# Transformer trunk layer: conv, attention, gating, gated FFN, norms

A Trainium2 kernel in Tile, and a series of changes to it. Each change is traced through the code, then its result is given.

The kernel loads 512 tokens of 2048 features into 16 tiles, transposes them into `hT` as high and low F32R halves, and forms every product with a streamed weight with three matmuls in `mm3`. Weights stream through `wchunk`: a sync DMA fills `raw`, and `split` writes `whi` on ScalarE and `wlo` on VectorE. A convolution branch, sixteen attention heads with running sums of softplus, and a spatial gating branch each end in `finish`, which normalises a tile into `Yn`. The result goes through `w_out` and is added to `x1`; a gated FFN with a three-tap convolution then updates `x1` in groups of four feature tiles, and a last norm writes the output. Intermediate tiles share 38 `s2k` slots, PSUM is divided into four `mm` and four `zz` banks, and Tile orders all engines from the recorded tile accesses.

## The inputs

The reference program's inputs, by name, type and shape:

~~~text
x: float32 [1, 512, 2048]
mix_norm: float32 [1, 2048]
w_in: float32 [1, 2048, 5120]
conv_w: float32 [1, 31, 512]
conv_b: float32 [1, 512]
conv_ln_g: float32 [1, 512]
conv_ln_b: float32 [1, 512]
sg_v_norm: float32 [1, 512]
sg_w: float32 [1, 4, 128, 128]
sg_b: float32 [1, 4, 128]
merge_norm: float32 [1, 2048]
w_out: float32 [1, 2048, 2048]
ffn_norm: float32 [1, 2048]
w_gate: float32 [1, 2048, 5632]
w_up: float32 [1, 2048, 5632]
ffn_conv_w: float32 [1, 3, 5632]
ffn_conv_b: float32 [1, 5632]
w_down: float32 [1, 5632, 2048]
final_norm: float32 [2048]
~~~

## The kernel

This version passes the check below.

~~~python
from contextlib import ExitStack
import concourse.bass as bass
import concourse.tile as tile
from concourse import mybir
from concourse.masks import make_identity
from concourse._compat import with_exitstack
F32 = mybir.dt.float32
F32R = mybir.dt.float32r
AF = mybir.ActivationFunctionType
ALU = mybir.AluOpType
P = 128
S = 512
D = 2048
KT = D // P
NT = S // P
DFF = 5632
NF = DFF // P
SBW = 1024
O_K, O_V, O_CV, O_SG = 1024, 2048, 3072, 4096
CVW = 512
SGW = 512
TAPS = 31
EPS = 1e-6
@with_exitstack
def trunk_kernel(
    ctx: ExitStack,
    tc: tile.TileContext,
    x, mix_norm, w_in, conv_w, conv_b, conv_ln_g, conv_ln_b, sg_v_norm, sg_w, sg_b,
    merge_norm, w_out, ffn_norm, w_gate, w_up, ffn_conv_w, ffn_conv_b, w_down, final_norm,
    out,
):
    nc = tc.nc
    x, out = x[0], out[0]
    w_in, w_out, w_gate, w_up, w_down = w_in[0], w_out[0], w_gate[0], w_up[0], w_down[0]
    const = ctx.enter_context(tc.tile_pool(name="const", bufs=1))
    act = ctx.enter_context(tc.tile_pool(name="act", bufs=32))
    wp = ctx.enter_context(tc.tile_pool(name="wp", bufs=3))
    sb = ctx.enter_context(tc.tile_pool(name="sb", bufs=1))
    psum = ctx.enter_context(tc.tile_pool(name="psum", bufs=1, space=bass.MemoryType.PSUM))
    NS2K = 38
    def s2k(name, dt=F32):
        return sb.tile([P, S], dt, tag="s2k", bufs=NS2K, name=name)
    def mm(name):
        return psum.tile([P, S], F32, tag="mm", bufs=4, name=name)
    def zz(name):
        return psum.tile([P, S], F32, tag="zz", bufs=4, name=name)
    def act_tile(name):
        return act.tile([P, S], F32R, tag="act", name=name)
    ident = const.tile([P, P], F32, name="ident")
    make_identity(nc, ident)
    rows_a = const.tile([64, P], F32, name="rows_a")
    for i, (v, n) in enumerate(((mix_norm, 16), (merge_norm, 16), (ffn_norm, 16))):
        nc.scalar.dma_start(out=rows_a[16 * i : 16 * i + n, :], in_=v[0].rearrange("(k p) -> k p", p=P))
    for i, v in enumerate((conv_b, conv_ln_g, conv_ln_b, sg_v_norm)):
        nc.scalar.dma_start(out=rows_a[48 + 4 * i : 52 + 4 * i, :], in_=v[0].rearrange("(k p) -> k p", p=P))
    xblk = []
    for b in range(4):
        t = [s2k(f"x_{b}_{tt}") for tt in range(NT)]
        for tt in range(NT):
            nc.sync.dma_start(out=t[tt], in_=x[tt * P : (tt + 1) * P, b * S : (b + 1) * S])
        xblk.append(t)
    rows_c = const.tile([TAPS * 4, P], F32, name="rows_c")
    nc.scalar.dma_start(out=rows_c, in_=conv_w[0].rearrange("k (c p) -> (k c) p", p=P))
    rows_f = [const.tile([2 * NF, P], F32, name=f"rows_f{i}") for i in range(2)]
    nc.scalar.dma_start(out=rows_f[0], in_=ffn_conv_w[0, 0:2].rearrange("k (c p) -> (k c) p", p=P))
    nc.scalar.dma_start(out=rows_f[1][0:NF, :], in_=ffn_conv_w[0, 2].rearrange("(c p) -> c p", p=P))
    nc.scalar.dma_start(out=rows_f[1][NF : 2 * NF, :], in_=ffn_conv_b[0].rearrange("(c p) -> c p", p=P))
    sgb = const.tile([P, SGW], F32, name="sgb")
    nc.scalar.dma_start(out=sgb, in_=sg_b[0].rearrange("h i -> (h i)").partition_broadcast(P))
    def columns(rows, n, name):
        ps = zz(f"ps_{name}")
        nc.tensor.transpose(out=ps[:, 0:n], in_=rows, identity=ident[0:n, 0:n])
        t = const.tile([P, n], F32, name=name)
        nc.vector.tensor_copy(t, ps[:, 0:n])
        return t
    cols_a = columns(rows_a, 64, "cols_a")
    def gcol(i):
        return cols_a[:, i : i + 1]
    ones_f = const.tile([P, P], F32, name="ones_f")
    nc.gpsimd.memset(ones_f, 1.0)
    neghalf = const.tile([P, 1], F32, name="neghalf")
    nc.gpsimd.memset(neghalf, -0.5)
    ones128 = const.tile([P, P], F32, name="ones128")
    nc.gpsimd.memset(ones128, 1.0 / 128)
    ones64 = const.tile([P, P], F32, name="ones64")
    nc.gpsimd.memset(ones64, 0.0)
    nc.gpsimd.memset(ones64[0:64, 0:64], 1.0 / 64)
    nc.gpsimd.memset(ones64[64:128, 64:128], 1.0 / 64)
    tri_f = const.tile([P, P], F32, name="tri_f")
    nc.gpsimd.memset(tri_f, -1.0)
    nc.gpsimd.affine_select(
        out=tri_f, in_=tri_f, pattern=[[-1, P]], base=0, channel_multiplier=1,
        compare_op=ALU.is_ge, fill=0.0,
    )
    tri = const.tile([P, P], F32R, name="tri")
    nc.gpsimd.tensor_copy(tri, tri_f)
    negones = const.tile([P, P], F32R, name="negones")
    nc.gpsimd.tensor_scalar_mul(negones, ones_f, -1.0)
    def rsqrt_(t):
        nc.gpsimd.tensor_tensor(out=t, in0=t, in1=neghalf.to_broadcast(list(t.shape)), op=ALU.pow)
    def split(hi, lo, src, eng_hi=None, eng_lo=None):
        if eng_hi is None:
            nc.scalar.copy(hi, src)
        else:
            eng_hi.tensor_copy(hi, src)
        (eng_lo or nc.vector).tensor_tensor(out=lo, in0=src, in1=hi.bitcast(F32), op=ALU.subtract)
    last_load = [None]
    def wchunk(src, k0, nk, c0, ncol):
        raw = wp.tile([P, nk, ncol], F32, tag="raw", bufs=3, name="w_raw")
        last_load[0] = nc.sync.dma_start(
            out=raw, in_=src[k0 * P : (k0 + nk) * P, c0 : c0 + ncol].rearrange("(k p) c -> p k c", p=P)
        )
        hi = wp.tile([P, nk, ncol], F32R, tag="whi", bufs=3, name="w_hi")
        lo = wp.tile([P, nk, ncol], F32R, tag="wlo", bufs=2, name="w_lo")
        split(hi, lo, raw)
        return hi, lo
    def mm3(o, lh, ll, rh, rl, first, last):
        nc.tensor.matmul(o, lhsT=lh, rhs=rh, start=first, stop=False, skip_group_check=True)
        nc.tensor.matmul(o, lhsT=lh, rhs=rl, start=False, stop=False, skip_group_check=True)
        return nc.tensor.matmul(o, lhsT=ll, rhs=rh, start=False, stop=last, skip_group_check=True)
    def proj_t(src, c0, h):
        banks = [mm("pt") for _ in range(2)]
        for kq in range(KT // 4):
            hi, lo = wchunk(src, 4 * kq, 4, c0, 256)
            for kk in range(4):
                kt = 4 * kq + kk
                for m in range(2):
                    cs = slice(m * P, (m + 1) * P)
                    mm3(banks[m], hi[:, kk, cs], lo[:, kk, cs], h[kt][0], h[kt][1], kt == 0, kt == KT - 1)
        return banks
    def proj_n(src, c0, h):
        banks = [mm("pn") for _ in range(2)]
        for kq in range(KT // 4):
            hi, lo = wchunk(src, 4 * kq, 4, c0, 256)
            for kk in range(4):
                kt = 4 * kq + kk
                for tt in range(NT):
                    ts_ = slice(tt * P, (tt + 1) * P)
                    half = (tt % 2) * 256
                    mm3(
                        banks[tt // 2][:, half : half + 256],
                        h[kt][0][:, ts_], h[kt][1][:, ts_], hi[:, kk, :], lo[:, kk, :],
                        kt == 0 and tt % 2 == 0, kt == KT - 1,
                    )
        return banks
    def token_stats(parts, name):
        rs = const.tile([P, NT], F32, name=f"rstd_{name}")
        for tt in range(NT):
            acc = const.tile([P, 4], F32, name=f"ssq_{name}{tt}")
            for b in range(4):
                junk = s2k("junk")
                nc.scalar.activation(junk, parts[b][tt], AF.Square, accum_out=acc[:, b : b + 1])
            nc.gpsimd.tensor_tensor(out=acc[:, 0:2], in0=acc[:, 0:2], in1=acc[:, 2:4], op=ALU.add)
            nc.gpsimd.tensor_tensor(out=acc[:, 0:1], in0=acc[:, 0:1], in1=acc[:, 1:2], op=ALU.add)
            nc.gpsimd.tensor_scalar(
                out=rs[:, tt : tt + 1], in0=acc[:, 0:1], scalar1=1.0 / D, scalar2=EPS, op0=ALU.mult, op1=ALU.add
            )
            rsqrt_(rs[:, tt : tt + 1])
        return rs
    def token_row(rs, name):
        ps = zz("ps_row")
        for tt in range(NT):
            dg = sb.tile([P, P], F32, tag="diag", bufs=2, name="diag")
            nc.gpsimd.tensor_scalar_mul(dg, ident, rs[:, tt : tt + 1])
            nc.tensor.matmul(ps[:, tt * P : (tt + 1) * P], lhsT=ones_f, rhs=dg, start=True, stop=True)
        r = const.tile([P, S], F32, name=f"row_{name}")
        nc.vector.tensor_copy(r, ps)
        return r
    def load_transposed(parts, b, tag_fn, g0):
        res = []
        for c in range(4):
            ps = tag_fn("ps_tr")
            for tt in range(NT):
                nc.tensor.transpose(
                    out=ps[:, tt * P : (tt + 1) * P], in_=parts[tt][:, c * P : (c + 1) * P], identity=ident
                )
            hi, lo = act_tile("hT_hi"), act_tile("hT_lo")
            g = gcol(g0 + 4 * b + c)
            nc.scalar.activation(hi, ps, AF.Copy, scale=g)
            nc.vector.scalar_tensor_tensor(
                out=lo, in0=ps, scalar=g, in1=hi.bitcast(F32), op0=ALU.mult, op1=ALU.subtract
            )
            res.append((hi, lo))
        return res
    hT = []
    for b in range(4):
        hT += load_transposed(xblk[b], b, mm if b % 2 == 0 else zz, 0)
    rstd1 = token_stats(xblk, "x")
    row1 = token_row(rstd1, "x")
    cols_c = columns(rows_c, TAPS * 4, "cols_c")
    cols_f = [columns(rows_f[i], 2 * NF, f"cols_f{i}") for i in range(2)]
    Yn = [None] * KT
    def finish(kt, Y, ones):
        sq = s2k("sq")
        nc.scalar.activation(sq, Y, AF.Square)
        ss = zz("ss")
        nc.tensor.matmul(ss, lhsT=ones, rhs=sq, start=True, stop=True)
        nc.vector.tensor_scalar_add(sq, ss, EPS)
        rsqrt_(sq)
        Yn[kt] = s2k("Yn")
        nc.vector.scalar_tensor_tensor(
            out=Yn[kt], in0=Y, scalar=gcol(16 + kt), in1=sq, op0=ALU.mult, op1=ALU.mult
        )
    def conv_tile(ct, a, s):
        h = a
        nc.gpsimd.tensor_tensor(out=h, in0=a, in1=s, op=ALU.mult)
        acc = s2k("cv_acc")
        def tap(k):
            return cols_c[:, 4 * k + ct : 4 * k + ct + 1]
        nc.vector.tensor_scalar(
            out=acc, in0=h, scalar1=tap(TAPS - 1), scalar2=gcol(48 + ct), op0=ALU.mult, op1=ALU.add
        )
        for k in range(TAPS - 2, -1, -1):
            sh = TAPS - 1 - k
            nc.vector.scalar_tensor_tensor(
                out=acc[:, sh:S], in0=h[:, 0 : S - sh], scalar=tap(k), in1=acc[:, sh:S], op0=ALU.mult, op1=ALU.add
            )
        mu = zz("mu")
        nc.tensor.matmul(mu, lhsT=ones64, rhs=acc, start=True, stop=True)
        nc.vector.tensor_tensor(out=acc, in0=acc, in1=mu, op=ALU.subtract)
        sq = s2k("cv_sq")
        nc.scalar.activation(sq, acc, AF.Square)
        var = zz("var")
        nc.tensor.matmul(var, lhsT=ones64, rhs=sq, start=True, stop=True)
        nc.vector.tensor_scalar_add(sq, var, EPS)
        rsqrt_(sq)
        nc.gpsimd.tensor_tensor(out=acc, in0=acc, in1=sq, op=ALU.mult)
        Y = s2k("cv_y")
        nc.scalar.activation(Y, acc, AF.Silu, bias=gcol(56 + ct), scale=gcol(52 + ct))
        finish(8 + ct, Y, ones64)
    for half in range(2):
        av = proj_t(w_in, O_CV + 256 * half, hT)
        a_sb = []
        for m in range(2):
            t = s2k("cv_a")
            nc.vector.tensor_tensor(out=t, in0=av[m], in1=row1, op=ALU.mult)
            a_sb.append(t)
        gv = proj_t(w_in, O_CV + CVW + 256 * half, hT)
        for m in range(2):
            t = s2k("cv_g")
            nc.vector.tensor_tensor(out=t, in0=gv[m], in1=row1, op=ALU.mult)
            nc.scalar.activation(t, t, AF.Sigmoid)
            conv_tile(2 * half + m, a_sb[m], t)
    def project_v(g):
        banks = proj_n(w_in, O_V + 256 * g, hT)
        tiles = []
        for tt in range(NT):
            vf = sb.tile([P, 256], F32, tag="vf", bufs=2, name="vf")
            src = banks[tt // 2][:, (tt % 2) * 256 : (tt % 2) * 256 + 256]
            nc.scalar.activation(vf, src, AF.Copy, scale=rstd1[:, tt : tt + 1])
            v = sb.tile([P, 4, 2, 64], F32R, tag="v", bufs=8, name="v")
            vfr = vf.rearrange("p (h d) -> p h d", h=4)
            nc.scalar.copy(v[:, :, 0, :], vfr)
            nc.vector.tensor_tensor(out=v[:, :, 1, :], in0=vfr, in1=v[:, :, 0, :].bitcast(F32), op=ALU.subtract)
            tiles.append(v)
        return tiles
    def project_q(g):
        banks = proj_t(w_in, 256 * g, hT)
        res = []
        for m in range(2):
            f = s2k("q_f")
            nc.vector.scalar_tensor_tensor(
                out=f, in0=banks[m], scalar=0.125, in1=row1, op0=ALU.mult, op1=ALU.mult
            )
            for i in range(2):
                a, b = slice(64 * i, 64 * i + 64), slice(64 - 64 * i, 128 - 64 * i)
                qt = s2k("qt", F32R)
                nc.scalar.copy(qt[a, :], f[a, :])
                nc.vector.tensor_tensor(out=qt[b, :], in0=f[a, :], in1=qt[a, :].bitcast(F32), op=ALU.subtract)
                res.append(qt)
        return res
    def project_k(g):
        banks = proj_t(w_in, O_K + 256 * g, hT)
        res = []
        for m in range(2):
            f = s2k("k_f")
            nc.vector.tensor_tensor(out=f, in0=banks[m], in1=row1, op=ALU.mult)
            for i in range(2):
                a, b = slice(64 * i, 64 * i + 64), slice(64 - 64 * i, 128 - 64 * i)
                k1, k2 = s2k("k1", F32R), s2k("k2", F32R)
                nc.scalar.copy(k1[a, :], f[a, :])
                nc.vector.tensor_tensor(out=k2[a, :], in0=f[a, :], in1=k1[a, :].bitcast(F32), op=ALU.subtract)
                nc.gpsimd.tensor_copy(k1[b, :], k1[a, :].bitcast(F32))
                nc.gpsimd.tensor_copy(k2[b, :], k2[a, :].bitcast(F32))
                res.append((k1, k2))
        return res
    def causal(t, c0, n):
        v = t[:, c0 : c0 + n * P].rearrange("p (n c) -> p n c", n=n)
        nc.gpsimd.affine_select(
            out=v, in_=v, pattern=[[0, n], [1, P]], base=0, channel_multiplier=-1,
            compare_op=ALU.is_gt, fill=0.0,
        )
    def attend(h, qt, k1, k2, v, ypair):
        hh = h % 2
        av = zz("av")
        sps = {}
        for bank in ("C", "B", "A"):
            z = zz("z_" + bank)
            segs = {"C": ((3, 0, 256), (2, 256, 256)), "B": ((1, 0, 128),), "A": ((0, 0, 0),)}[bank]
            lo_c, hi_c = {"C": (128, 512), "B": (0, 384), "A": (0, 512)}[bank]
            real = slice(lo_c, hi_c)
            for n, (j, c, t0) in enumerate(segs):
                ks = slice(j * P, (j + 1) * P)
                o = z[:, c : c + S - t0]
                nc.tensor.matmul(o, lhsT=k1[:, ks], rhs=qt[:, t0:S], start=n == 0, stop=False, skip_group_check=True)
                nc.tensor.matmul(o, lhsT=k2[:, ks], rhs=qt[:, t0:S], start=False, stop=False, skip_group_check=True)
            e = s2k("e")
            nc.scalar.activation(e[:, real], z[:, real], AF.Abs)
            nc.scalar.activation(e[:, real], e[:, real], AF.Exp, scale=-1.0)
            nc.scalar.activation(e[:, real], e[:, real], AF.Ln, bias=1.0)
            nc.vector.scalar_tensor_tensor(
                out=e[:, real], in0=z[:, real], scalar=0.0, in1=e[:, real], op0=ALU.max, op1=ALU.add
            )
            causal(e, lo_c, 2 if bank == "C" else 1)
            sh, sl = s2k("sp_hi", F32R), s2k("sp_lo", F32R)
            if bank == "C":
                nc.gpsimd.memset(sh[:, 0:P].bitcast(F32), 0.0)
                nc.gpsimd.memset(sl[:, 0:P].bitcast(F32), 0.0)
            split(sh[:, real], sl[:, real], e[:, real])
            for part in (sh, sl):
                for j, c, t0 in segs:
                    w = S - t0
                    nc.tensor.matmul(
                        z[:, c : c + w], lhsT=tri, rhs=part[:, c : c + w], start=False, stop=False,
                        skip_group_check=True,
                    )
            for pi in range(2):
                if bank == "C":
                    offs = ((256, 256, sh if pi == 0 else sl, 0),)
                else:
                    c3 = {"B": 128, "A": 256}[bank]
                    offs = ((c3, 256, sps["C"][pi], 0), (c3, 256, sps["C"][pi], 256))
                    if bank == "A":
                        offs += ((128, 384, sps["B"][pi], 0),)
                for c, w, src, sc in offs:
                    nc.tensor.matmul(
                        z[:, c : c + w], lhsT=negones, rhs=src[:, sc : sc + w], start=False, stop=False,
                        skip_group_check=True,
                    )
            sps[bank] = (sh, sl)
            wt = s2k("w")
            nc.scalar.activation(wt[:, real], z[:, real], AF.Exp)
            causal(wt, lo_c, 2 if bank == "C" else 1)
            wh, wl = s2k("wt_hi", F32R), s2k("wt_lo", F32R)
            if bank == "C":
                nc.gpsimd.memset(wh[:, 0:P].bitcast(F32), 0.0)
                nc.gpsimd.memset(wl[:, 0:P].bitcast(F32), 0.0)
            split(wh[:, real], wl[:, real], wt[:, real], eng_hi=nc.gpsimd)
            for pi, part in enumerate((wh, wl)):
                for n, (j, c, t0) in enumerate(segs):
                    nc.tensor.matmul(
                        av[:, t0:S], lhsT=v[j][:, h % 4].rearrange("p a d -> p (a d)"), rhs=part[:, c : c + S - t0],
                        start=bank == "C" and n == 0 and pi == 0, stop=False, skip_group_check=True,
                    )
        a, b = slice(64 * hh, 64 * hh + 64), slice(64 - 64 * hh, 128 - 64 * hh)
        nc.scalar.copy(ypair[a, :], av[b, :])
        nc.vector.tensor_tensor(out=ypair[a, :], in0=ypair[a, :], in1=av[a, :], op=ALU.add)
    def attend_group(g, q, k, v):
        for pr in range(2):
            ypair = s2k("ypair")
            for i in range(2):
                hl = 2 * pr + i
                attend(4 * g + hl, q[hl], k[hl][0], k[hl][1], v, ypair)
            finish(2 * g + pr, ypair, ones64)
    prev = None
    for g in range(4):
        v = project_v(g)
        q = project_q(g)
        k = project_k(g)
        attend_group(g, q, k, v)
    wst = const.tile([P, 4, P], F32, name="wst")
    wraw = s2k("wraw")
    nc.sync.dma_start(out=wraw.rearrange("p (h j) -> p h j", h=4), in_=sg_w[0].rearrange("h i j -> i h j"))
    ps = zz("ps_ws")
    for h in range(4):
        nc.tensor.transpose(out=ps[:, h * P : (h + 1) * P], in_=wraw[:, h * P : (h + 1) * P], identity=ident)
    nc.vector.tensor_copy(wst, ps.rearrange("p (h i) -> p h i", h=4))
    nc.gpsimd.memset(wst[64:128, :, 0:64], 0.0)
    uT = []
    for half in range(2):
        banks = proj_t(w_in, O_SG + 256 * half, hT)
        for m in range(2):
            t = s2k("sg_u")
            nc.vector.tensor_tensor(out=t, in0=banks[m], in1=row1, op=ALU.mult)
            nc.scalar.activation(t, t, AF.Gelu_apprx_tanh)
            uT.append(t)
    vn = [s2k("sg_v") for _ in range(NT)]
    for half in range(2):
        banks = proj_n(w_in, O_SG + SGW + 256 * half, hT)
        for tt in range(NT):
            dst = vn[tt][:, 256 * half : 256 * half + 256]
            src = banks[tt // 2][:, (tt % 2) * 256 : (tt % 2) * 256 + 256]
            nc.scalar.activation(dst, src, AF.Gelu_apprx_tanh, scale=rstd1[:, tt : tt + 1])
            st = sb.tile([P, 2], F32, tag="sgst", bufs=4, name="sgst")
            for i in range(2):
                junk = sb.tile([P, P], F32, tag="sgj", bufs=2, name="sgj")
                nc.scalar.activation(junk, dst[:, i * P : (i + 1) * P], AF.Square, accum_out=st[:, i : i + 1])
            nc.gpsimd.tensor_scalar(out=st, in0=st, scalar1=1.0 / P, scalar2=EPS, op0=ALU.mult, op1=ALU.add)
            rsqrt_(st)
            for i in range(2):
                sl = dst[:, i * P : (i + 1) * P]
                nc.gpsimd.tensor_scalar_mul(sl, sl, st[:, i : i + 1])
        for i in range(2):
            h = 2 * half + i
            mx = zz("mixed")
            for n in range(NT):
                nc.tensor.matmul(
                    mx[:, n * P : (n + 1) * P], lhsT=vn[n][:, h * P : (h + 1) * P], rhs=wst[:, h, :],
                    start=True, stop=True,
                )
            Y = s2k("sg_y")
            nc.vector.scalar_tensor_tensor(
                out=Y.rearrange("p (n i) -> p n i", n=NT), in0=mx.rearrange("p (n i) -> p n i", n=NT),
                scalar=gcol(60 + h), in1=sgb[:, None, h * P : (h + 1) * P].to_broadcast([P, NT, P]),
                op0=ALU.mult, op1=ALU.add,
            )
            nc.gpsimd.tensor_tensor(out=Y, in0=Y, in1=uT[h], op=ALU.mult)
            finish(12 + h, Y, ones128)
    order = list(range(8, 12)) + list(range(0, 8)) + list(range(12, 16))
    yT = {}
    for kt in order:
        hi, lo = act_tile("yT_hi"), act_tile("yT_lo")
        split(hi, lo, Yn[kt])
        yT[kt] = (hi, lo)
    x1 = [[None] * NT for _ in range(4)]
    hT2 = []
    for nb in range(4):
        tag_fn = mm if nb % 2 == 0 else zz
        banks = [tag_fn("po") for _ in range(NT)]
        for tt in range(NT):
            x1[nb][tt] = s2k("x1")
            with tc.issue_after(last_load[0].ins):
                nc.sync.dma_start(out=x1[nb][tt], in_=x[tt * P : (tt + 1) * P, nb * S : (nb + 1) * S])
        for kp in range(KT // 2):
            kts = order[2 * kp : 2 * kp + 2]
            hi, lo = wchunk(w_out, kts[0], 2, nb * S, S)
            for kk, kt in enumerate(kts):
                first, last = kp == 0 and kk == 0, kp == KT // 2 - 1 and kk == 1
                for tt in range(NT):
                    ts_ = slice(tt * P, (tt + 1) * P)
                    end = mm3(banks[tt], yT[kt][0][:, ts_], yT[kt][1][:, ts_], hi[:, kk, :], lo[:, kk, :], first, last)
        for tt in range(NT):
            nc.vector.tensor_tensor(out=x1[nb][tt], in0=x1[nb][tt], in1=banks[tt], op=ALU.add)
    with tc.issue_after(end.ins):
        for nb in range(4):
            hT2 += load_transposed(x1[nb], nb, mm if nb % 2 == 0 else zz, 32)
    rstd2 = token_stats(x1, "x1")
    row2 = token_row(rstd2, "x1")
    def down(nf0, tT, nb):
        banks = [zz("pd") for _ in range(NT)]
        for fp in range(2):
            hi, lo = wchunk(w_down, nf0 + 2 * fp, 2, nb * S, S)
            for kk in range(2):
                f = 2 * fp + kk
                for tt in range(NT):
                    ts_ = slice(tt * P, (tt + 1) * P)
                    mm3(banks[tt], tT[f][0][:, ts_], tT[f][1][:, ts_], hi[:, kk, :], lo[:, kk, :], f == 0, f == 3)
        for tt in range(NT):
            nc.vector.tensor_tensor(out=x1[nb][tt], in0=x1[nb][tt], in1=banks[tt], op=ALU.add)
    def fcol(k, f):
        return cols_f[k // 2][:, (k % 2) * NF + f : (k % 2) * NF + f + 1]
    prev = None
    for g in range(NF // 4):
        cur = []
        for half in range(2):
            f0 = 4 * g + 2 * half
            gate = proj_t(w_gate, f0 * P, hT2)
            sil = []
            for m in range(2):
                f = f0 + m
                gs = s2k("ff_g")
                nc.vector.tensor_tensor(out=gs, in0=gate[m], in1=row2, op=ALU.mult)
                c = s2k("ff_c")
                nc.scalar.activation(c, gs, AF.Identity, bias=fcol(3, f), scale=fcol(2, f))
                for k in (1, 0):
                    sh = 2 - k
                    nc.vector.scalar_tensor_tensor(
                        out=c[:, sh:S], in0=gs[:, 0 : S - sh], scalar=fcol(k, f), in1=c[:, sh:S],
                        op0=ALU.mult, op1=ALU.add,
                    )
                nc.scalar.activation(c, c, AF.Silu)
                sil.append(c)
            if prev is not None:
                down(4 * g - 4, prev, 2 * half)
            up = proj_t(w_up, f0 * P, hT2)
            for m in range(2):
                t = s2k("ff_t")
                nc.vector.tensor_tensor(out=t, in0=up[m], in1=row2, op=ALU.mult)
                nc.gpsimd.tensor_tensor(out=t, in0=t, in1=sil[m], op=ALU.mult)
                th, tl = s2k("t_hi", F32R), s2k("t_lo", F32R)
                split(th, tl, t)
                cur.append((th, tl))
            if prev is not None:
                down(4 * g - 4, prev, 2 * half + 1)
        prev = cur
    for nb in range(4):
        down(NF - 4, prev, nb)
    fin = [s2k("fin") for _ in range(4)]
    for nb in range(4):
        nc.sync.dma_start(out=fin[nb], in_=final_norm[nb * S : (nb + 1) * S].partition_broadcast(P))
    rstd3 = token_stats(x1, "o")
    for tt in range(NT):
        for nb in range(4):
            o = x1[nb][tt]
            nc.vector.scalar_tensor_tensor(
                out=o, in0=o, scalar=rstd3[:, tt : tt + 1], in1=fin[nb], op0=ALU.mult, op1=ALU.mult
            )
            nc.sync.dma_start(out=out[tt * P : (tt + 1) * P, nb * S : (nb + 1) * S], in_=o)
_INS = ['x', 'mix_norm', 'w_in', 'conv_w', 'conv_b', 'conv_ln_g', 'conv_ln_b', 'sg_v_norm', 'sg_w', 'sg_b',
        'merge_norm', 'w_out', 'ffn_norm', 'w_gate', 'w_up', 'ffn_conv_w', 'ffn_conv_b', 'w_down', 'final_norm']
_OUTS = [((1, 512, 2048), 'float32')]
def kernel(**inputs):
    import numpy as _np
    import concourse.bacc as _bacc
    import concourse.tile as _tile
    from concourse import mybir as _mybir
    from concourse.bass_utils import run_bass_kernel_spmd as _run
    nc = _bacc.Bacc("TRN2", target_bir_lowering=False, num_devices=1)
    arrays, args = {}, []
    for name in _INS:
        a = _np.ascontiguousarray(inputs[name])
        arrays[f"in_{name}_dram"] = a
        args.append(nc.dram_tensor(f"in_{name}_dram", a.shape, _mybir.dt.from_np(a.dtype), kind="ExternalInput").ap())
    for i, (shape, dtype) in enumerate(_OUTS):
        dt = _mybir.dt.from_np(_np.dtype(dtype))
        args.append(nc.dram_tensor(f"out_{i}_dram", shape, dt, kind="ExternalOutput").ap())
    with _tile.TileContext(nc) as tc:
        trunk_kernel(tc, *args)
    r = _run(nc, [arrays], core_ids=[0])
    got = tuple(r.results[0][f"out_{i}_dram"] for i in range(len(_OUTS)))
    return got[0]
~~~

## The check

Each version is built for the chip and then run in the instruction-level simulator with its race detector on. The run must end, and the outputs must be finite and agree with the reference within bounds. A version can fail by a data race (a PSUM bank conflict among them), a semaphore race, a deadlock, NaN or inf, wrong values, a read of memory that it has not written, or a refusal by the build. The simulator fills memory that was never written with NaN and refuses most reads of bytes that still belong to an earlier tile. Tile gives a tile its slot at its first write; tiles of one tag take their slots in the order in which the code first writes them, while other ready work may be reordered; a deadlock over slots is found when the kernel is built.

## Change 1, to the kernel above

~~~diff
--- before.py
+++ after.py
@@ -78,8 +78,6 @@
         return cols_a[:, i : i + 1]
     ones_f = const.tile([P, P], F32, name="ones_f")
     nc.gpsimd.memset(ones_f, 1.0)
-    neghalf = const.tile([P, 1], F32, name="neghalf")
-    nc.gpsimd.memset(neghalf, -0.5)
     ones128 = const.tile([P, P], F32, name="ones128")
     nc.gpsimd.memset(ones128, 1.0 / 128)
     ones64 = const.tile([P, P], F32, name="ones64")
@@ -96,8 +94,21 @@
     nc.gpsimd.tensor_copy(tri, tri_f)
     negones = const.tile([P, P], F32R, name="negones")
     nc.gpsimd.tensor_scalar_mul(negones, ones_f, -1.0)
-    def rsqrt_(t):
-        nc.gpsimd.tensor_tensor(out=t, in0=t, in1=neghalf.to_broadcast(list(t.shape)), op=ALU.pow)
+    neghalf = const.tile([P, 1], F32, name="neghalf")
+    nc.gpsimd.memset(neghalf, -0.5)
+    eps_t = const.tile([P, 1], F32, name="eps_t")
+    nc.gpsimd.memset(eps_t, EPS)
+    def rstd_cols(out_, in_, n):
+        nc.gpsimd.tensor_scalar(out=out_, in0=in_, scalar1=1.0 / n, scalar2=EPS, op0=ALU.mult, op1=ALU.add)
+        nc.gpsimd.tensor_tensor(out=out_, in0=out_, in1=neghalf.to_broadcast(list(out_.shape)), op=ALU.pow)
+    def rstd_wide(out_, ms):
+        nc.scalar.activation(out_, ms, AF.Ln, bias=eps_t)
+        nc.scalar.activation(out_, out_, AF.Exp, scale=-0.5)
+        t = s2k("newton")
+        nc.gpsimd.tensor_tensor(out=t, in0=out_, in1=out_, op=ALU.mult)
+        nc.vector.scalar_tensor_tensor(out=t, in0=ms, scalar=EPS, in1=t, op0=ALU.add, op1=ALU.mult)
+        nc.gpsimd.tensor_scalar(out=t, in0=t, scalar1=-0.5, scalar2=1.5, op0=ALU.mult, op1=ALU.add)
+        nc.gpsimd.tensor_tensor(out=out_, in0=out_, in1=t, op=ALU.mult)
     def split(hi, lo, src, eng_hi=None, eng_lo=None):
         if eng_hi is None:
             nc.scalar.copy(hi, src)
@@ -112,7 +123,8 @@
         )
         hi = wp.tile([P, nk, ncol], F32R, tag="whi", bufs=3, name="w_hi")
         lo = wp.tile([P, nk, ncol], F32R, tag="wlo", bufs=2, name="w_lo")
-        split(hi, lo, raw)
+        with tc.high_priority(1500):
+            split(hi, lo, raw)
         return hi, lo
     def mm3(o, lh, ll, rh, rl, first, last):
         nc.tensor.matmul(o, lhsT=lh, rhs=rh, start=first, stop=False, skip_group_check=True)
@@ -152,10 +164,7 @@
                 nc.scalar.activation(junk, parts[b][tt], AF.Square, accum_out=acc[:, b : b + 1])
             nc.gpsimd.tensor_tensor(out=acc[:, 0:2], in0=acc[:, 0:2], in1=acc[:, 2:4], op=ALU.add)
             nc.gpsimd.tensor_tensor(out=acc[:, 0:1], in0=acc[:, 0:1], in1=acc[:, 1:2], op=ALU.add)
-            nc.gpsimd.tensor_scalar(
-                out=rs[:, tt : tt + 1], in0=acc[:, 0:1], scalar1=1.0 / D, scalar2=EPS, op0=ALU.mult, op1=ALU.add
-            )
-            rsqrt_(rs[:, tt : tt + 1])
+            rstd_cols(rs[:, tt : tt + 1], acc[:, 0:1], D)
         return rs
     def token_row(rs, name):
         ps = zz("ps_row")
@@ -195,8 +204,7 @@
         nc.scalar.activation(sq, Y, AF.Square)
         ss = zz("ss")
         nc.tensor.matmul(ss, lhsT=ones, rhs=sq, start=True, stop=True)
-        nc.vector.tensor_scalar_add(sq, ss, EPS)
-        rsqrt_(sq)
+        rstd_wide(sq, ss)
         Yn[kt] = s2k("Yn")
         nc.vector.scalar_tensor_tensor(
             out=Yn[kt], in0=Y, scalar=gcol(16 + kt), in1=sq, op0=ALU.mult, op1=ALU.mult
@@ -222,8 +230,7 @@
         nc.scalar.activation(sq, acc, AF.Square)
         var = zz("var")
         nc.tensor.matmul(var, lhsT=ones64, rhs=sq, start=True, stop=True)
-        nc.vector.tensor_scalar_add(sq, var, EPS)
-        rsqrt_(sq)
+        rstd_wide(sq, var)
         nc.gpsimd.tensor_tensor(out=acc, in0=acc, in1=sq, op=ALU.mult)
         Y = s2k("cv_y")
         nc.scalar.activation(Y, acc, AF.Silu, bias=gcol(56 + ct), scale=gcol(52 + ct))
@@ -395,8 +402,7 @@
             for i in range(2):
                 junk = sb.tile([P, P], F32, tag="sgj", bufs=2, name="sgj")
                 nc.scalar.activation(junk, dst[:, i * P : (i + 1) * P], AF.Square, accum_out=st[:, i : i + 1])
-            nc.gpsimd.tensor_scalar(out=st, in0=st, scalar1=1.0 / P, scalar2=EPS, op0=ALU.mult, op1=ALU.add)
-            rsqrt_(st)
+            rstd_cols(st, st, P)
             for i in range(2):
                 sl = dst[:, i * P : (i + 1) * P]
                 nc.gpsimd.tensor_scalar_mul(sl, sl, st[:, i : i + 1])
~~~

The change replaces `rsqrt_` with `rstd_cols` for narrow statistics and `rstd_wide`, an `AF.Ln`/`AF.Exp` reciprocal root with a correction through a `newton` tile, and raises the priority of `split` in `wchunk`. Two things are to be checked: whether the 38 `s2k` slots still cover every tile live when `newton` is first written, and whether the prioritised `split` keeps an obtainable slot order for `whi` and `wlo`.

`newton` is first written by `nc.gpsimd.tensor_tensor(out=t, in0=out_, in1=out_, op=ALU.mult)` and last read by the multiply that closes `rstd_wide`, so code order holds one at a time. The fullest such point is `finish(12 + h, Y, ones128)`: at h = 0 it holds 12 `Yn`, 3 `uT`, 4 `vn`, `Y`, `sq` and `newton`, which is 22 slots. The FFN, without `newton`, peaks at 16 `x1`, 8 tiles of `prev`, 6 of `cur`, `t`, `th` and `tl`, which is 33. Both fit in 38, and since slots go out in code order, the oldest unissued write always finds one. `y(1.5 - 0.5(ms + EPS)y*y)` is the Newton step for a reciprocal root, so the values hold.

Each `wchunk` is followed by every `mm3` on its `hi` and `lo` before the next `wchunk`. Code order therefore holds one chunk against 3 `whi` and 2 `wlo` slots. Priority chooses among ready instructions. The matmuls that free a slot stand earlier in the code and need nothing from the waiting `split`.

Verdict: it passes the check.

Result: the version passed the check.

## Change 2, on top of change 1

~~~diff
--- before.py
+++ after.py
@@ -104,11 +104,6 @@
     def rstd_wide(out_, ms):
         nc.scalar.activation(out_, ms, AF.Ln, bias=eps_t)
         nc.scalar.activation(out_, out_, AF.Exp, scale=-0.5)
-        t = s2k("newton")
-        nc.gpsimd.tensor_tensor(out=t, in0=out_, in1=out_, op=ALU.mult)
-        nc.vector.scalar_tensor_tensor(out=t, in0=ms, scalar=EPS, in1=t, op0=ALU.add, op1=ALU.mult)
-        nc.gpsimd.tensor_scalar(out=t, in0=t, scalar1=-0.5, scalar2=1.5, op0=ALU.mult, op1=ALU.add)
-        nc.gpsimd.tensor_tensor(out=out_, in0=out_, in1=t, op=ALU.mult)
     def split(hi, lo, src, eng_hi=None, eng_lo=None):
         if eng_hi is None:
             nc.scalar.copy(hi, src)
@@ -123,8 +118,7 @@
         )
         hi = wp.tile([P, nk, ncol], F32R, tag="whi", bufs=3, name="w_hi")
         lo = wp.tile([P, nk, ncol], F32R, tag="wlo", bufs=2, name="w_lo")
-        with tc.high_priority(1500):
-            split(hi, lo, raw)
+        split(hi, lo, raw)
         return hi, lo
     def mm3(o, lh, ll, rh, rl, first, last):
         nc.tensor.matmul(o, lhsT=lh, rhs=rh, start=first, stop=False, skip_group_check=True)
~~~

The change deletes the `newton` correction from `rstd_wide`, leaving `AF.Ln` followed by `AF.Exp`, and takes `split` in `wchunk` out of `tc.high_priority(1500)`. Two things are to be checked: whether the table-evaluated result in `out_` is accurate enough by itself for the output bounds, and whether `split` at ordinary priority still lets `raw`, `whi` and `wlo` slots be released in the order the code needs.

`out_` is `exp(-0.5 * ln(ms + EPS))`. `ms` is a mean of squares, so the argument of `AF.Ln` is at least 1e-6 and the argument of `AF.Exp` is at most about 6.91. The Trainium skill, "ScalarE: Activation LUTs", gives at most 187 ULP for exp over [-10, 10], about 2.2e-5 relative. An error d in the logarithm becomes a relative error of d/2, so even d = 1e-3 gives 5e-4. `out_` then only multiplies `acc` or `Y`, so it passes on with the same relative size. `attend` in the version it starts from already sends uncorrected `AF.Ln` and `AF.Exp` results into the output. The accuracy suffices.

`raw` has 3 slots, `whi` 3 and `wlo` 2. `proj_t`, `proj_n`, `down` and the `w_out` loop each call `wchunk` and then issue all `mm3` calls on that chunk before the next call. In code order one chunk is live, so the oldest unissued `split` meets only slots whose readers precede it. Ordinary priority changes which ready instruction goes first, and the slots are released in order.

Verdict: it passes the check.

Result: the version passed the check.

## Change 3, to the kernel above

~~~diff
--- before.py
+++ after.py
@@ -340,12 +340,11 @@
             sps[bank] = (sh, sl)
             wt = s2k("w")
             nc.scalar.activation(wt[:, real], z[:, real], AF.Exp)
-            causal(wt, lo_c, 2 if bank == "C" else 1)
             wh, wl = s2k("wt_hi", F32R), s2k("wt_lo", F32R)
             if bank == "C":
                 nc.gpsimd.memset(wh[:, 0:P].bitcast(F32), 0.0)
                 nc.gpsimd.memset(wl[:, 0:P].bitcast(F32), 0.0)
-            split(wh[:, real], wl[:, real], wt[:, real], eng_hi=nc.gpsimd)
+            split(wh[:, real], wl[:, real], wt[:, real], eng_hi=nc.vector)
             for pi, part in enumerate((wh, wl)):
                 for n, (j, c, t0) in enumerate(segs):
                     nc.tensor.matmul(
~~~

The change removes the `causal` call on `wt` in `attend` and moves the copy that forms `wh` from `nc.gpsimd` to `nc.vector`. Two things are to be checked: whether `wt` holds zero at every masked position of the diagonal blocks before it reaches the `av` matmuls, and whether `wl` is computed from the completed `wh` when both are written by `nc.vector`.

`wt` is written by `nc.scalar.activation(wt[:, real], z[:, real], AF.Exp)` and goes through `split` into `wh` and `wl`, the `rhs` of the `av` matmuls. The call `causal(e, lo_c, ...)` zeroes `e` where key p >= query c; it leaves `z` as it is. `tri` is -1 where its row is at or past its column, so for a masked key it sums only zeroed softplus terms. The `negones` products start at column 128 in banks B and A, past their diagonal blocks; in bank C what reaches a diagonal block is the zeroed columns 0 to 127 of `sh` and `sl`. A masked entry of `z` thus keeps the raw score s, and `wt` holds exp(s), a positive number, at 128 * 129 / 2 = 8,256 positions of each diagonal block.

For `wl`, the VectorE copy writes `wh` and the VectorE subtraction reads it; Tile records that read after write, so the pair is consistent.

The pair faithfully carries the unmasked weights. Query 0 should weigh no key and sums 128 values; each query adds itself and later tokens of its block, so the attention output is wrong.

Verdict: it gives wrong values.

Result: the version gave wrong values.

~~~text
output 0 (1, 512, 2048): relative error 1.151e+00 (under 2e-2 is asked for); farthest at (0, 325, 1519): -5.4259233474731445 for 10.841267585754395
~~~

## Change 4, to the kernel above

~~~diff
--- before.py
+++ after.py
@@ -37,7 +37,7 @@
     wp = ctx.enter_context(tc.tile_pool(name="wp", bufs=3))
     sb = ctx.enter_context(tc.tile_pool(name="sb", bufs=1))
     psum = ctx.enter_context(tc.tile_pool(name="psum", bufs=1, space=bass.MemoryType.PSUM))
-    NS2K = 38
+    NS2K = 37
     def s2k(name, dt=F32):
         return sb.tile([P, S], dt, tag="s2k", bufs=NS2K, name=name)
     def mm(name):
@@ -46,6 +46,7 @@
         return psum.tile([P, S], F32, tag="zz", bufs=4, name=name)
     def act_tile(name):
         return act.tile([P, S], F32R, tag="act", name=name)
+    nc.scalar.preload_act_table_set("natural_log_exp_and_others")
     ident = const.tile([P, P], F32, name="ident")
     make_identity(nc, ident)
     rows_a = const.tile([64, P], F32, name="rows_a")
~~~

The change lowers `NS2K` from 38 to 37 and adds a `preload_act_table_set` call for `natural_log_exp_and_others` before the first tile is made. Two things are to be checked: whether 37 slots cover the largest set of `s2k` tiles that must be live together in any phase, and whether every later activation still runs with a table set that contains its function.

Counting `s2k` tiles in code order gives the need of each phase. The input holds 16 `x` tiles and one `junk`, 17. Attention is fullest at the first head of group 3: 10 `Yn`, 4 `qt`, 8 `k1`/`k2`, and 7 inside `attend` (two `sps` pairs with `w`, `wt_hi`, `wt_lo`), 29. Gating reaches 22. The FFN is largest: 16 `x1`, 8 of `prev`, 6 of `cur`, then `t`, `th`, `tl`, 33. The final norm holds 16 `x1`, 4 `fin` and one `junk`, 21. Slots are taken in code order, so with 37 the oldest unissued write always finds one free or freed by earlier code.

The preload names a set that holds exp and ln. Later code also uses `AF.Silu`, `AF.Sigmoid` and `AF.Gelu_apprx_tanh`. The Trainium skill, "ScalarE: Activation LUTs", states that a compiler pass places a load before every activation that needs one. A set loaded at the start is replaced when another function needs its own, so each activation finds its table.

Verdict: it passes the check.

Result: the version passed the check.

## Change 5, to the kernel above

~~~diff
--- before.py
+++ after.py
@@ -112,7 +112,8 @@
         )
         hi = wp.tile([P, nk, ncol], F32R, tag="whi", bufs=3, name="w_hi")
         lo = wp.tile([P, nk, ncol], F32R, tag="wlo", bufs=2, name="w_lo")
-        split(hi, lo, raw)
+        with tc.high_priority(1500):
+            split(hi, lo, raw)
         return hi, lo
     def mm3(o, lh, ll, rh, rl, first, last):
         nc.tensor.matmul(o, lhsT=lh, rhs=rh, start=first, stop=False, skip_group_check=True)
~~~

The change wraps the `split` call in `wchunk` in `tc.high_priority(1500)`, so its copy and subtraction are scheduled ahead of other ready work. Two things are to be checked: whether the raised `split` can wait for `whi` and `wlo` slots without blocking the work that releases them, and whether each `split` still reads `raw` only after its load has landed.

A chunk takes one `whi` slot of 3 and one `wlo` slot of 2. Its readers are the `mm3` calls of the same trip, which stand in the code before the next `wchunk`. A raised `split` two chunks ahead waits for `wlo` to be released by those earlier matmuls. They read the earlier `hi` and `lo` and the activation tiles and write their own `mm` or `zz` banks, none of which the waiting `split` produces. `tc.high_priority(1500)` moves `split` ahead of other ready work; while its slot is held it is not ready, so the releasing matmuls and the evacuations before them are still issued. The wait points backwards only.

`raw` is written by `nc.sync.dma_start` and read by `nc.scalar.copy(hi, src)` and by the `ALU.subtract` that also reads `hi`. Tile records the load as the producer of `raw` and makes both readers wait for its completion. The `with` block changes priority and leaves those dependencies in place. A load into a reused `raw` slot likewise waits for both readers of the earlier chunk, so each `split` sees its own landed data.

Verdict: it passes the check.

Result: the version passed the check.
